# Initialisation of the norm statistics tile at the start of the second stage's vector block

A Trainium2 kernel in raw Bass, reviewed for correctness before it was run.

## The reference

~~~python
import jax, jax.numpy as jnp
from jax import lax
import numpy as np
D_MODEL = 2048
BATCH = 1
SEQ = 512
DEPTH = 1
DEC_BATCH = 8
DEC_SEQ = 16
PAST_LEN = 512
CHUNK = 64
CONV_DIM = 1024
CONV_WIDTH = 31
DN_HEADS = 8
DN_DK = 128
DN_DV = 128
DN_KEY = DN_HEADS * DN_DK
DN_VAL = DN_HEADS * DN_DV
DN_CONV_WIDTH = 4
DN_CONV_CH = 2 * DN_KEY + DN_VAL
N_BRANCH = 2
PEER_HEADS = 8
PEER_QDIM = 256
PEER_HALF = PEER_QDIM // 2
N_KEYS = 128
N_EXPERTS = N_KEYS * N_KEYS
PEER_TOPK = 16
PEER_BLOCK = 64
EPS = 1e-6
IN_SPLITS = (2 * CONV_DIM, DN_CONV_CH, DN_HEADS, DN_HEADS, DN_VAL, N_BRANCH * D_MODEL)
IN_DIM = sum(IN_SPLITS)
kernel_name = 'streaming_conv_gdn_peer'
def rms_norm(x, g):
    xf = x.astype(jnp.float32)
    y = xf * lax.rsqrt(jnp.mean(xf * xf, axis=-1, keepdims=True) + EPS)
    return (y * g.astype(jnp.float32)).astype(x.dtype)
def layer_norm(x, g, b):
    xf = x.astype(jnp.float32)
    mu = jnp.mean(xf, axis=-1, keepdims=True)
    var = jnp.mean(jnp.square(xf - mu), axis=-1, keepdims=True)
    y = (xf - mu) * lax.rsqrt(var + EPS)
    return (y * g.astype(jnp.float32) + b.astype(jnp.float32)).astype(x.dtype)
def l2_normalize(x):
    return x * lax.rsqrt(jnp.sum(x * x, axis=-1, keepdims=True) + EPS)
def causal_dwconv(x, prefix, w):
    xp = jnp.concatenate([prefix.astype(x.dtype), x], axis=1)
    y = lax.conv_general_dilated(xp, w[:, None, :].astype(x.dtype), window_strides=(1,), padding='VALID',
                                 dimension_numbers=('NWC', 'WIO', 'NWC'), feature_group_count=x.shape[-1])
    return y, xp[:, -(w.shape[0] - 1):]
def gated_delta_chunked(q, k, v, beta, g, s0, chunk):
    bsz, t_len, h, dk = q.shape
    dv = v.shape[-1]
    n_blk = t_len // chunk
    def blk(a):
        return jnp.swapaxes(a.reshape((bsz, n_blk, chunk) + a.shape[2:]), 2, 3)
    q, k, v, beta, g = blk(q), blk(k), blk(v), blk(beta), blk(g)
    G = jnp.cumsum(g, axis=-1)
    causal = jnp.tril(jnp.ones((chunk, chunk), bool))
    strict = jnp.tril(jnp.ones((chunk, chunk), bool), -1)
    decay = jnp.exp(jnp.where(causal, G[..., :, None] - G[..., None, :], -jnp.inf))
    kk = jnp.einsum('bnhid,bnhjd->bnhij', k, k)
    a_mat = jnp.where(strict, beta[..., :, None] * kk * decay, 0.0) + jnp.eye(chunk, dtype=jnp.float32)
    gam = jnp.exp(G)
    rhs = jnp.concatenate([beta[..., None] * v, (beta * gam)[..., None] * k], axis=-1)
    sol = lax.linalg.triangular_solve(a_mat, rhs, left_side=True, lower=True)
    u_blk, w_blk = sol[..., :dv], sol[..., dv:]
    qk = jnp.einsum('bnhid,bnhjd->bnhij', q, k) * decay
    qg = q * gam[..., None]
    kd = k * jnp.exp(G[..., -1:] - G)[..., None]
    gl = jnp.exp(G[..., -1])
    def step(s, inp):
        u_c, w_c, qk_c, qg_c, kd_c, gl_c = inp
        delta = u_c - jnp.einsum('bhck,bhkv->bhcv', w_c, s)
        o = jnp.einsum('bhck,bhkv->bhcv', qg_c, s) + jnp.einsum('bhij,bhjv->bhiv', qk_c, delta)
        s = gl_c[..., None, None] * s + jnp.einsum('bhck,bhcv->bhkv', kd_c, delta)
        return s, o
    xs = (jnp.moveaxis(u_blk, 1, 0), jnp.moveaxis(w_blk, 1, 0), jnp.moveaxis(qk, 1, 0),
          jnp.moveaxis(qg, 1, 0), jnp.moveaxis(kd, 1, 0), jnp.moveaxis(gl, 1, 0))
    s_fin, o = lax.scan(step, s0, xs)
    o = jnp.swapaxes(jnp.moveaxis(o, 0, 1), 2, 3).reshape(bsz, t_len, h, dv)
    return o, s_fin
def mixer(xn, conv_prev, dconv_prev, s_prev, w_in, conv_dw_w, conv_dw_b, conv_ln_g, conv_ln_b, conv_pw2,
          dn_conv_w, dn_a_log, dn_dt_bias, dn_norm_g, dn_w_o, w_out, chunk):
    bsz, t_len, _ = xn.shape
    f32 = jnp.float32
    pts = [sum(IN_SPLITS[:i + 1]) for i in range(len(IN_SPLITS) - 1)]
    glu, qkv, b_raw, a_raw, z, gates = jnp.split(xn @ w_in, pts, axis=-1)
    c_in = glu[..., :CONV_DIM] * jax.nn.sigmoid(glu[..., CONV_DIM:])
    c, conv_new = causal_dwconv(c_in, conv_prev, conv_dw_w)
    c = jax.nn.silu(layer_norm(c + conv_dw_b, conv_ln_g, conv_ln_b))
    y_conv = c @ conv_pw2
    qkv, dconv_new = causal_dwconv(qkv, dconv_prev, dn_conv_w)
    qkv = jax.nn.silu(qkv)
    q, k, v = jnp.split(qkv, [DN_KEY, 2 * DN_KEY], axis=-1)
    q = l2_normalize(q.reshape(bsz, t_len, DN_HEADS, DN_DK).astype(f32)) * (DN_DK ** -0.5)
    k = l2_normalize(k.reshape(bsz, t_len, DN_HEADS, DN_DK).astype(f32))
    v = v.reshape(bsz, t_len, DN_HEADS, DN_DV).astype(f32)
    beta = jax.nn.sigmoid(b_raw.astype(f32))
    g = -jnp.exp(dn_a_log.astype(f32)) * jax.nn.softplus(a_raw.astype(f32) + dn_dt_bias.astype(f32))
    o, s_new = gated_delta_chunked(q, k, v, beta, g, s_prev.astype(f32), chunk)
    o = o * lax.rsqrt(jnp.mean(o * o, axis=-1, keepdims=True) + EPS) * dn_norm_g.astype(f32)
    o = o * jax.nn.silu(z.reshape(bsz, t_len, DN_HEADS, DN_DV).astype(f32))
    y_dn = o.reshape(bsz, t_len, DN_VAL).astype(xn.dtype) @ dn_w_o
    g_conv, g_dn = jnp.split(jax.nn.sigmoid(gates), 2, axis=-1)
    out = (g_conv * y_conv + g_dn * y_dn) @ w_out
    return out, conv_new, dconv_new, s_new.astype(xn.dtype)
def peer(xn, w_q, sub_keys, u, v):
    bsz, t_len, d = xn.shape
    x2 = xn.reshape(-1, d)
    n = x2.shape[0]
    q = (x2 @ w_q).reshape(n, PEER_HEADS, 2, PEER_HALF)
    s = jnp.einsum('nhpd,hpkd->nhpk', q, sub_keys).astype(jnp.float32)
    s_top, i_top = lax.top_k(s, PEER_TOPK)
    cand = (s_top[:, :, 0, :, None] + s_top[:, :, 1, None, :]).reshape(n, PEER_HEADS, PEER_TOPK * PEER_TOPK)
    cand_idx = (i_top[:, :, 0, :, None] * N_KEYS + i_top[:, :, 1, None, :]).reshape(n, PEER_HEADS, PEER_TOPK * PEER_TOPK)
    s_fin, pos = lax.top_k(cand, PEER_TOPK)
    idx = jnp.take_along_axis(cand_idx, pos, axis=-1)
    gate = jax.nn.softmax(s_fin, axis=-1).astype(xn.dtype)
    n_blk = -(-n // PEER_BLOCK)
    pad = n_blk * PEER_BLOCK - n
    xp = jnp.pad(x2, ((0, pad), (0, 0))).reshape(n_blk, PEER_BLOCK, d)
    ip = jnp.pad(idx, ((0, pad), (0, 0), (0, 0))).reshape(n_blk, PEER_BLOCK, PEER_HEADS, PEER_TOPK)
    gp = jnp.pad(gate, ((0, pad), (0, 0), (0, 0))).reshape(n_blk, PEER_BLOCK, PEER_HEADS, PEER_TOPK)
    def block(args):
        xb, ib, gb = args
        hid = jnp.einsum('pd,phkd->phk', xb, u[ib])
        act = jax.nn.gelu(hid) * gb
        return jnp.einsum('phk,phkd->pd', act, v[ib])
    out = lax.map(block, (xp, ip, gp)).reshape(-1, d)[:n]
    return out.reshape(bsz, t_len, d)
def trunk(x, conv_st, dconv_st, dn_st, W, norm_final_g, chunk):
    new_c, new_dc, new_s = [], [], []
    for l in range(DEPTH):
        xn = rms_norm(x, W['norm_mix_g'][l])
        out, c_st, dc_st, s_st = mixer(xn, conv_st[l], dconv_st[l], dn_st[l], W['w_in'][l], W['conv_dw_w'][l],
                                       W['conv_dw_b'][l], W['conv_ln_g'][l], W['conv_ln_b'][l], W['conv_pw2'][l],
                                       W['dn_conv_w'][l], W['dn_a_log'][l], W['dn_dt_bias'][l], W['dn_norm_g'][l],
                                       W['dn_w_o'][l], W['w_out'][l], chunk)
        x = x + out
        x = x + peer(rms_norm(x, W['norm_ffn_g'][l]), W['peer_w_q'][l], W['peer_sub_keys'][l],
                     W['peer_u'][l], W['peer_v'][l])
        new_c.append(c_st)
        new_dc.append(dc_st)
        new_s.append(s_st)
    y = rms_norm(x, norm_final_g)
    return y, jnp.stack(new_c), jnp.stack(new_dc), jnp.stack(new_s)
def setup_inputs(seed: int = 0) -> dict:
    key = jax.random.key(seed)
    ks = jax.random.split(key, 32)
    f32 = jnp.float32
    def nrm(k, shape, s):
        return jax.random.normal(k, shape, f32) * s
    L = DEPTH
    dt = jnp.exp(jax.random.uniform(ks[13], (L, DN_HEADS), f32, np.log(1e-3), np.log(1e-1)))
    return {
        'x_prompt': nrm(ks[0], (BATCH, SEQ, D_MODEL), 1.0),
        'x_sample': nrm(ks[1], (DEC_BATCH, DEC_SEQ, D_MODEL), 1.0),
        'state_conformer_conv': nrm(ks[2], (L, DEC_BATCH, CONV_WIDTH - 1, CONV_DIM), 0.5),
        'state_delta_conv': nrm(ks[3], (L, DEC_BATCH, DN_CONV_WIDTH - 1, DN_CONV_CH), 1.0),
        'state_delta': nrm(ks[4], (L, DEC_BATCH, DN_HEADS, DN_DK, DN_DV), 0.1),
        'norm_mix_g': 1.0 + nrm(ks[5], (L, D_MODEL), 0.02),
        'w_in': nrm(ks[6], (L, D_MODEL, IN_DIM), D_MODEL ** -0.5),
        'conv_dw_w': nrm(ks[7], (L, CONV_WIDTH, CONV_DIM), CONV_WIDTH ** -0.5),
        'conv_dw_b': nrm(ks[8], (L, CONV_DIM), 0.02),
        'conv_ln_g': 1.0 + nrm(ks[9], (L, CONV_DIM), 0.02),
        'conv_ln_b': nrm(ks[10], (L, CONV_DIM), 0.02),
        'conv_pw2': nrm(ks[11], (L, CONV_DIM, D_MODEL), CONV_DIM ** -0.5),
        'dn_conv_w': nrm(ks[12], (L, DN_CONV_WIDTH, DN_CONV_CH), DN_CONV_WIDTH ** -0.5),
        'dn_a_log': jnp.log(jax.random.uniform(ks[14], (L, DN_HEADS), f32, 1.0, 16.0)),
        'dn_dt_bias': dt + jnp.log(-jnp.expm1(-dt)),
        'dn_norm_g': 1.0 + nrm(ks[15], (L, DN_DV), 0.02),
        'dn_w_o': nrm(ks[16], (L, DN_VAL, D_MODEL), DN_VAL ** -0.5),
        'w_out': nrm(ks[17], (L, D_MODEL, D_MODEL), D_MODEL ** -0.5),
        'norm_ffn_g': 1.0 + nrm(ks[18], (L, D_MODEL), 0.02),
        'peer_w_q': nrm(ks[19], (L, D_MODEL, PEER_HEADS * PEER_QDIM), D_MODEL ** -0.5),
        'peer_sub_keys': nrm(ks[20], (L, PEER_HEADS, 2, N_KEYS, PEER_HALF), PEER_HALF ** -0.5),
        'peer_u': nrm(ks[21], (L, N_EXPERTS, D_MODEL), D_MODEL ** -0.5),
        'peer_v': nrm(ks[22], (L, N_EXPERTS, D_MODEL), 0.5),
        'norm_final_g': 1.0 + nrm(ks[23], (D_MODEL,), 0.02),
    }
def reference(x_prompt, x_sample, state_conformer_conv, state_delta_conv, state_delta, norm_mix_g, w_in,
              conv_dw_w, conv_dw_b, conv_ln_g, conv_ln_b, conv_pw2, dn_conv_w, dn_a_log, dn_dt_bias, dn_norm_g,
              dn_w_o, w_out, norm_ffn_g, peer_w_q, peer_sub_keys, peer_u, peer_v, norm_final_g):
    W = {'norm_mix_g': norm_mix_g, 'w_in': w_in, 'conv_dw_w': conv_dw_w, 'conv_dw_b': conv_dw_b,
         'conv_ln_g': conv_ln_g, 'conv_ln_b': conv_ln_b, 'conv_pw2': conv_pw2, 'dn_conv_w': dn_conv_w,
         'dn_a_log': dn_a_log, 'dn_dt_bias': dn_dt_bias, 'dn_norm_g': dn_norm_g, 'dn_w_o': dn_w_o,
         'w_out': w_out, 'norm_ffn_g': norm_ffn_g, 'peer_w_q': peer_w_q, 'peer_sub_keys': peer_sub_keys,
         'peer_u': peer_u, 'peer_v': peer_v}
    bp = x_prompt.shape[0]
    dt_ = x_prompt.dtype
    zc = jnp.zeros((DEPTH, bp, CONV_WIDTH - 1, CONV_DIM), dt_)
    zdc = jnp.zeros((DEPTH, bp, DN_CONV_WIDTH - 1, DN_CONV_CH), dt_)
    zs = jnp.zeros((DEPTH, bp, DN_HEADS, DN_DK, DN_DV), dt_)
    y_prompt, pc, pdc, ps = trunk(x_prompt, zc, zdc, zs, W, norm_final_g, CHUNK)
    y_sample, sc, sdc, ss = trunk(x_sample, state_conformer_conv, state_delta_conv, state_delta, W,
                                  norm_final_g, x_sample.shape[1])
    return (y_prompt, y_sample, pc, pdc, ps, sc, sdc, ss)
_drawn_inputs = setup_inputs
def setup_inputs(seed=0):
    import zlib
    import numpy as np
    out = dict(_drawn_inputs(seed))
    spreads = {}
    factors = {'conv_ln_b': 8.201,
     'dn_norm_g': 9.749,
     'norm_final_g': 23.699,
     'conv_dw_b': 2.795,
     'conv_ln_g': 3.432,
     'norm_ffn_g': 2.727}
    for name, (base, spread) in spreads.items():
        noise = np.random.default_rng([zlib.crc32(name.encode()), seed]).standard_normal(out[name].shape)
        drawn = base * np.exp(spread * noise) if base else spread * noise
        out[name] = __import__('jax').numpy.asarray(drawn.astype(out[name].dtype))
    for name, factor in factors.items():
        out[name] = (out[name] * factor).astype(out[name].dtype)
    return out
~~~

## The kernel before

This version passed the check below.

Parts that the change does not touch are left out, as marked.

~~~python
from contextlib import ExitStack
import concourse.bass as bass
from concourse import mybir
P = 128
D = 2048
NP_TOK = 512
NB, NT = 8, 16
T = NP_TOK + NB * NT
TILES = T // P
PT = NP_TOK // P
KD = D // P
CONV = 1024
CW = 31
NC = CONV // P
H = 8
DCW = 4
PH = 8
TOPK = 16
NK = 128
NE = NK * NK
HP = 2 * PH
SLOTS = PH * TOPK
EPS = 1e-6
LEVELS = 7
OCW = 256
NOC = D // OCW
# ... lines 27 to 29 left out
ALU = mybir.AluOpType
ACT = mybir.ActivationFunctionType
X = mybir.AxisListType.X
PCOLS = {}
# ... lines 34 to 38 left out
PW = _o
IDENT, ONES, TRI_P, TRI_S, BLK_S, LEV0 = range(6)
NCONST = LEV0 + LEVELS
KINDS = ("q", "k", "v", "gate", "glu")
QPAD = NP_TOK + DCW - 1 + NB * (NT + DCW - 1)
CPAD = NP_TOK + CW - 1 + NB * (NT + CW - 1)
QLEN = QPAD - (DCW - 1)
CLEN = CPAD - (CW - 1)
DT = 3
TD = DT * P
GT = TILES - DT
ET = 4
CHUNKS = NK // ET
SPLIT = 2
WHOLE = ET - SPLIT
UNIT = 8 * P
NU = 2 * ET
GRP = SLOTS * GT // CHUNKS
GTOK = 48
SELW = (3 * DT + 2 * GT) * SLOTS
UW = 2 * UNIT
GB = 8
HT = T // 2
GLN, GTILE = 8, 6
NGU = H + 2 * KD
RAWMOVE = 2 * len(KINDS) * NC + 2 * GLN + 2
def build(nc, x_prompt, x_sample, consts, params, conv_prefix, dconv_prefix, state_in, w_ba, w_first, w_units,
          keys, ffn_g, final_g, peer_u, peer_v, u_units, v_units,
          y_prompt, y_sample, conv_new_p, dconv_new_p, state_new_p, conv_new_s, dconv_new_s, state_new_s):
    with ExitStack() as ctx:
        first = ctx.enter_context(ExitStack())
        def sb(name, shape, dt=F32):
            return first.enter_context(nc.sbuf_tensor(name, shape, dt))
        dram = {n: nc.dram_tensor(n, shape, F32, kind="Internal").ap() for n, shape in (
# ... lines 73 to 77 left out
        def sem(name):
            first_sems.append(first.enter_context(nc.semaphore(name)))
            return first_sems[-1]
        with ExitStack() as later:
            later.enter_context(nc.sbuf_tensor("first_const", [P, P], F32))
            alo = later.enter_context(nc.sbuf_tensor("alo", [P, 2 * SPLIT, TD], F32R))
        cst = ctx.enter_context(nc.sbuf_tensor("cst", [P, NCONST, P], F32))
        par = ctx.enter_context(nc.sbuf_tensor("par", [P, PW], F32))
        with ExitStack() as later:
            xhi, xlo = (later.enter_context(nc.sbuf_tensor(n, [P, KD, TD], F32R)) for n in ("xhi", "xlo"))
        CT, QT, VT, KT, XHI, XLO, TM = 0, 5120, 10240, 15360, 20480, 30720, 40960
        HW = 8 * P
        RING = 5
        with ExitStack() as later:
            later.enter_context(nc.sbuf_tensor("first_below_vt", [P, VT], F32))
            hi5, lo5 = (later.enter_context(nc.sbuf_tensor(n, [P, RING, HW], F32R)) for n in ("hi5", "lo5"))
            xhi1, xlo1 = (later.enter_context(nc.sbuf_tensor(n, [P, KD, T], F32R)) for n in ("xhi1", "xlo1"))
        with ExitStack() as later:
            later.enter_context(nc.sbuf_tensor("first_below_kt", [P, KT], F32))
            hi2, lo2 = (later.enter_context(nc.sbuf_tensor(n, [P, 2, HW], F32R)) for n in ("hi2", "lo2"))
        KEEP = 20480
        keep = ctx.enter_context(nc.sbuf_tensor("keep", [P, KEEP], F32))
        ps = [ctx.enter_context(nc.psum_tensor(f"ps{i}", [P, 1024], F32)) for i in range(4)]
        END = 49152
        MRING = 42680
# ... lines 103 to 155 left out
        NPROJ = 2 * len(KINDS) * NC
        raw_ld, hi_done, lo_done, unit_done = [sem(f"raw_ld{i}") for i in range(2)], sem("hi_done"), sem("lo_done"), sem("unit_done")
        TCOLS = [(0, slice(0, HT)), (512, slice(HT, T))]
# ... lines 159 to 165 left out
        CPB = TM + 3 * QPAD
        CACC = [CPB + CPAD, CPB + 2 * CPAD]
        QACC = [CPB + 3 * CPAD, CPB + 3 * CPAD + QPAD]
        SIG = QACC[1] + QPAD
        SQ = SIG + T
# ... lines 171 to 180 left out
        prefix_done["c"], cstate_out = (ctx.enter_context(nc.semaphore(n)) for n in ("prefix_done_c", "cstate_out"))
# ... lines 182 to 189 left out
        PSK = {"q": 0, "k": 1, "v": 2, "gate": 0, "glu": 1}
        SRC = {"q": 0, "k": 1}
# ... lines 192 to 204 left out
        LSQ = TM
        LMEAN = TM + 2 * T
        SLOT = [TM + 1024 * i for i in range(8)] + [CT + 2048, CT + 3072]
        kc, qc, vc, eb, qkd, atb, tb, ttb, xb, atl = (at(o, H, P) for o in SLOT)
        kq = at(SLOT[0], 2, H * P)
        ST = KT + 4 * HW
# ... lines 211 to 223 left out
        PER = 2 * 48
        NLAST = NGU - GLN - PT * GTILE
# ... lines 226 to 884 left out
        def _(v):
            v.memset(epsc[:], EPS)
            v.memset(at(pads["q"], DCW - 1), 0.0)
            v.memset(at(pads["k"], DCW - 1), 0.0)
# ... lines 889 to 893 left out
            def mean_square(t):
                v.wait_ge(ld_x[t], 16)
                v.tensor_tensor_reduce(out=at(CT, D), in0=xin[:, t, :], in1=xin[:, t, :], scale=1.0 / D, scalar=EPS,
                                       op0=ALU.mult, op1=ALU.add, accum_out=small[:, 8 + t:9 + t]).then_inc(msq, 1)
                v.wait_ge(root, t + 1)
# ... lines 899 to 953 left out
            NL = 3 * DCW - 3 + CW
# ... lines 955 to 1049 left out
            def delta(t, streams, w, tot, gsrc, bsrc, lk, cols):
# ... lines 1051 to 1122 left out
                lk(v.tensor_reduce(smalld[:, 152:160], eb, X, ALU.add))
                lk(v.tensor_scalar(smalld[:, 136:144], smalld[:, 152:160], 1.0 / P, EPS, ALU.mult, ALU.add))
                v.sem_inc(dd["oss"], 1)
                w(dd["oroot"], tot(1, 1))
# ... lines 1127 to 1158 left out
            with v.Fori(0, PT) as t:
                NLK = 18
# ... lines 1161 to 1206 left out
        class Stage:
# ... lines 1208 to 1211 left out
            def sb(self, name, shape, dt=F32):
                return self.mem.enter_context(nc.sbuf_tensor(f"{self.name}_{name}", shape, dt))
            def sem(self, name):
                self.sems.append(self.mem.enter_context(nc.semaphore(f"{self.name}_{name}")))
# ... lines 1216 to 1248 left out
        with ExitStack() as later:
            vlo = later.enter_context(nc.sbuf_tensor("vlo", [P, 2, 2 * SPLIT * P], F32R))
        sel = ctx.enter_context(nc.sbuf_tensor("sel", [P, SELW], F32))
        st = Stage("d")
        MN, EN, QN = KD, 2 * NOC, HP
        ring = [at(KT + i * D, UW) for i in range(2)]
        nsm = st.sb("nsm", [P, 4, TILES])
        iota_i, iota16 = st.sb("iota_i", [P, TOPK], mybir.dt.int32), st.sb("iota16", [P, TOPK])
        with ExitStack() as early:
            mhi, mlo = (early.enter_context(nc.sbuf_tensor(f"d_{n}", [P, KD, T], F32R)) for n in ("mhi", "mlo"))
            whi, wlo = (early.enter_context(nc.sbuf_tensor(f"d_{n}", [P, 2, UW], F32R)) for n in ("whi", "wlo"))
# ... lines 1260 to 1278 left out
        XC = -(-(VT - KD * TD) // TD)
# ... lines 1280 to 1289 left out
        NCAND = 5 * TOPK
        NS = TILES * TOPK
# ... lines 1292 to 1302 left out
        w_hi, w_lo, w_done, wo_mm, wo_add, xr_ld, g_ld = (
            st.sem(n) for n in ("w_hi", "w_lo", "w_done", "wo_mm", "wo_add", "xr_ld", "g_ld"))
        n_sq, n_root, n_rs, n_done, n_tr, n_hi, n_lo, spill_done, eps_set, xlo_free = (
            st.sem(n) for n in ("n_sq", "n_root", "n_rs", "n_done", "n_tr", "n_hi", "n_lo", "spill_done", "eps_set", "xlo_free"))
        x1_out = [st.sem(f"x1_out{t}") for t in range(TILES)]
        q_mm, key_ld, q_evac, s_mm, s_evac, tk_done, tk_link, sel_pre, sel_exp, iota_st, selected = (
# ... lines 1309 to 1312 left out
        TR_BANK = (3, 0, 3, 0, 3, 0, 1, 2, 3, 2)
        ADDED = NOC * TILES
# ... lines 1315 to 1355 left out
            sp.wait_ge(selected, 1)
        @block.tensor
        def _(pe, st=st):
            def branch(r, j):
                w3 = mring[r].rearrange("p (k c) -> p k c", c=P)
                x = of if j else cz
                for k in range(8):
                    for o, c in TCOLS:
                        m = pe.matmul(ps[2 * r + j][:, o:o + c.stop - c.start], w3[:, 8 * j + k, :], x[:, k, c], start=k == 0, stop=k == 7)
                return m
            for r in range(2):
                branch(r, 1)
            pe.wait_ge(cz_ld, 16)
            for r in range(2):
                branch(r, 0).then_inc(m_mm, 1)
            with pe.Fori(1, MN // 2) as i:
                for r in range(2):
                    st.count(pe, "pe", m_ld[r], 16 * i)
                    st.count(pe, "pe", mg_out, 2 * i + r - 1)
                    branch(r, 0)
                    branch(r, 1).then_inc(m_mm, 1)
            def weights(kh):
                return tuple(w[:, kh, :].rearrange("p (k c) -> p k c", k=8) for w in (whi, wlo))
            def high(t, kh, wh):
                for k in range(8):
                    for x in (mhi, mlo):
                        m = pe.matmul(oc_bank(t), x[:, 8 * kh + k, t * P:(t + 1) * P], wh[:, k, :], start=kh == 0 and k == 0 and x is mhi, stop=False)
            def low(t, kh, wl):
                for k in range(8):
                    m = pe.matmul(oc_bank(t), mhi[:, 8 * kh + k, t * P:(t + 1) * P], wl[:, k, :], start=False, stop=kh == 1 and k == 7)
                return m
            pe.sem_inc(w_done, 2)
            pe.wait_ge(m_lo, 8)
            pe.wait_ge(mg_out, MN)
            with pe.Fori(0, NOC - 1) as oc:
                for kh in range(2):
                    wh, wl = weights(kh)
                    st.count(pe, "pe", w_hi, 2 * oc + kh + 1)
                    if kh:
                        pe.wait_ge(m_lo, MN)
                    for t in range(TILES):
                        if kh == 0:
                            st.count(pe, "pe", wo_add, oc * TILES + t + 1)
                        high(t, kh, wh)
                    st.count(pe, "pe", w_lo, 2 * oc + kh + 1)
                    for t in range(TILES):
                        m = low(t, kh, wl)
                        if kh:
                            m.then_inc(wo_mm, 1)
                    if kh == 0:
                        m.then_inc(w_done, 1)
                    else:
                        st.count(pe, "pe", wo_mm, oc * TILES + TILES)
                        pe.sem_inc(w_done, 1)
            def transpose(t):
                pe.wait_ge(n_done, t + 1)
                for half in range(2):
                    n = 2 * t + half
                    if n == 1:
                        pe.wait_ge(wo_add, ADDED + 2)
                    elif n == 6:
                        pe.wait_ge(wo_add, ADDED + 4)
                    elif n == 7:
                        pe.wait_ge(wo_add, ADDED + 5)
                    elif n > 1:
                        pe.wait_ge(n_lo, n if n == 9 else n - 3 if n == 8 else n - 1)
                    for k in range(8):
                        kk = half * 8 + k
                        m = pe.transpose(ps[TR_BANK[n]][:, k * P:(k + 1) * P], x1[:, t, kk * P:(kk + 1) * P], ident)
                    m.then_inc(n_tr, 1)
            for t in range(TILES):
                pe.wait_ge(wo_add, (NOC - 1) * TILES + t + 1)
                for kh in range(2):
                    wh, wl = weights(kh)
                    pe.wait_ge(w_hi, EN - 1 + kh)
                    high(t, kh, wh)
                    pe.wait_ge(w_lo, EN - 1 + kh)
                    m = low(t, kh, wl)
                m.then_inc(wo_mm, 1)
                if t >= 2:
                    transpose(t - 2)
            transpose(3)
            pe.wait_ge(iota_st, 2)
            def scores(j, r):
                st.count(pe, "pe", q_evac, j + 1)
                st.count(pe, "pe", s_evac, j + 1)
                for t in range(TILES):
                    m = pe.matmul(ps[2 + r][:, t * P:(t + 1) * P], qh[:, t * P:(t + 1) * P],
                                  keyT[:, bass.ds(j, 1), :].rearrange("p a n -> p (a n)"), start=True, stop=True)
                m.then_inc(s_mm, 1)
            def query_rows(r, cols, k0, k1, lows):
                wh, wl = (w[:, r, :].rearrange("p (k c) -> p k c", c=P) for w in (whi, wlo))
                for k in range(k0, k1):
                    for w, x in ((wl, mhi),) if lows else ((wh, mhi), (wh, mlo)):
                        for o, c in cols:
                            m = pe.matmul(ps[r][:, o:o + c.stop - c.start], w[:, k, :], x[:, k, c],
                                          start=not lows and k == 0 and x is mhi, stop=lows and k == KD - 1)
                return m
            def query(i, r, first):
                j = 2 * i + r
                st.count(pe, "pe", w_hi, j + (EN + 1))
                if not first:
                    st.count(pe, "pe", q_evac, j - 1)
                query_rows(r, TCOLS, 0, 4, False)
                if first:
                    pe.wait_ge(key_ld, 16)
                scores(j - 1, 1 - r)
                query_rows(r, TCOLS, 4, KD, False)
                st.count(pe, "pe", w_lo, j + (EN + 1))
                query_rows(r, TCOLS, 0, KD, True).then_inc(q_mm, 1)
            pe.wait_ge(w_hi, EN + 1)
            pe.wait_ge(n_lo, 6)
            query_rows(0, TCOLS[:1], 0, KD, False)
            pe.wait_ge(w_lo, EN + 1)
            query_rows(0, TCOLS[:1], 0, KD, True)
            transpose(4)
            pe.wait_ge(n_lo, 2 * TILES)
            query_rows(0, TCOLS[1:], 0, KD, False)
            query_rows(0, TCOLS[1:], 0, KD, True).then_inc(q_mm, 1)
            query(0, 1, True)
            with pe.Fori(1, QN // 2) as i:
                for r in range(2):
                    query(i, r, False)
            scores(QN - 1, 1)
        @block.scalar
        def _(act, st=st):
            def merged(n):
                st.count(act, "act", mg_out, n + 1)
                act.activation(mhi[:, bass.ds(n, 1), :].rearrange("p a t -> p (a t)"), mrow, ACT.Copy).then_inc(m_hi, 1)
            def weight(m, r):
                st.count(act, "act", unit_ld[r], 8 * m + (16 - 8 * r))
                if type(m) is int:
                    act.wait_ge(m_mm, MN - 1 + r)
                st.count(act, "act", w_done, m + 1)
                act.activation(whi[:, r, :], ring[r], ACT.Copy).then_inc(w_hi, 1)
            with act.Fori(0, MN - 1) as n:
                merged(n)
            weight(0, 0)
            merged(MN - 1)
            weight(1, 1)
            with act.Fori(1, EN // 2) as i:
                for r in range(2):
                    weight(2 * i + r, r)
            def square(t):
                act.wait_ge(wo_add, ADDED + t + 1)
                act.activation(junk, x1[:, t, :], ACT.Square, accum_out=nsm[:, 0, t:t + 1]).then_inc(n_sq, 1)
                act.wait_ge(n_sq, t + 1)
                act.activation(nsm[:, 2, t:t + 1], nsm[:, 0, t:t + 1], ACT.Sqrt, bias=nsm[:, 1, 0:1], scale=1.0 / D).then_inc(n_root, 1)
            def high_rows(t):
                for half in range(2):
                    act.wait_ge(n_tr, 2 * t + half + 1)
                    act.activation(rows_of(mhi, t, half), ps8(TR_BANK[2 * t + half]), ACT.Copy).then_inc(n_hi, 1)
            def query_weight(j, r):
                st.count(act, "act", unit_ld[r], 8 * j + (8 * EN + 16 - 8 * r))
                if type(j) is int:
                    act.wait_ge(wo_mm, NOC * TILES)
                else:
                    st.count(act, "act", q_mm, j - 1)
                act.activation(whi[:, r, :], ring[r], ACT.Copy).then_inc(w_hi, 1)
            act.wait_ge(eps_set, 1)
            square(0)
            square(1)
            square(2)
            high_rows(0)
            square(3)
            high_rows(1)
            query_weight(0, 0)
            square(4)
            high_rows(2)
            high_rows(3)
            query_weight(1, 1)
            high_rows(4)
            act.sem_inc(s_evac, 2)
            for k in range(4):
                act.activation(piece(xhi, k), piece(mhi, k)[:, :, 0:TD], ACT.Copy)
            def exponent(h):
                st.count(act, "act", sel_pre, h + 1)
                act.activation(ex.rearrange("p t k -> p (t k)"), gate.rearrange("p t k -> p (t k)"), ACT.Exp).then_inc(sel_exp, 1)
            def scored(i, r, more):
                j = 2 * i + r
                st.count(act, "act", q_mm, j + 1)
                act.activation(qh.rearrange("p (a b) -> p a b", a=2), halves(ps[r][:]), ACT.Copy).then_inc(q_evac, 1)
                if more:
                    query_weight(2 * i + (r + 2), r)
                st.count(act, "act", s_mm, j + 1)
                st.count(act, "act", tk_done, j + 1)
                act.activation(sc[r].rearrange("p a b -> p (a b)"), ps[2 + r][:, 0:T], ACT.Copy).then_inc(s_evac, 1)
                if r == 0:
                    exponent(i)
            with act.Fori(0, QN // 2 - 1) as i:
                for r in range(2):
                    scored(i, r, True)
            for r in range(2):
                scored(QN // 2 - 1, r, False)
            act.activation(xlo[:, XC:KD, :], mlo[:, XC:KD, 0:TD], ACT.Copy)
            exponent(PH)
            act.wait_ge(xlo_free, 1)
            act.activation(xlo[:, XC // 2:XC, :], mlo[:, XC // 2:XC, 0:TD], ACT.Copy)
        @block.vector
        def _(v, st=st):
            v.memset(nsm[:], EPS).then_inc(eps_set, 1)
            with v.Fori(0, MN // 2) as i:
                for r in range(2):
                    n = 2 * i + r
                    st.count(v, "dve", gin_ld[r], 32 * i + 32)
                    st.count(v, "dve", m_mm, n + 1)
                    for j in range(2):
                        g3 = gin[r][:, j, :].rearrange("p (a b) -> p a b", a=2)
                        v.tensor_tensor(g3, g3, halves(ps[2 * r + j][:]), ALU.mult).then_inc(mg_t, 1)
                    st.count(v, "dve", mg_t, 4 * i + 2 * r + 2)
                    v.tensor_tensor(mrow, gin[r][:, 0, :], gin[r][:, 1, :], ALU.add).then_inc(mg_out, 1)
                    st.count(v, "dve", mg_out, n + 1)
                    st.count(v, "dve", m_hi, n + 1)
                    lo, hi = (w[:, bass.ds(n, 1), :].rearrange("p a t -> p (a t)") for w in (mlo, mhi))
                    v.tensor_tensor(lo, mrow, hi.bitcast(F32), ALU.subtract).then_inc(m_lo, 1)
                    st.count(v, "dve", m_lo, n + 1)
            v.sem_inc(wo_add, TILES)
            v.wait_ge(xr_ld, 32)
            def add(oc, t):
                st.count(v, "dve", wo_mm, oc * TILES + t + 1)
                part = x1[:, t, bass.ds(oc * OCW, OCW)]
                v.tensor_tensor(part, part, oc_bank(t), ALU.add).then_inc(wo_add, 1)
            with v.Fori(0, NOC - 1) as oc:
                for t in range(TILES):
                    add(oc, t)
            v.wait_ge(g_ld, 16)
            def norm(t):
                v.wait_ge(n_root, t + 1)
                v.reciprocal(nsm[:, 3, t:t + 1], nsm[:, 2, t:t + 1]).then_inc(n_rs, 1)
                v.wait_ge(n_rs, t + 1)
                v.wait_ge(x1_out[t], 16)
                v.scalar_tensor_tensor(x1[:, t, :], x1[:, t, :], nsm[:, 3, t:t + 1], gain, ALU.mult, ALU.mult).then_inc(n_done, 1)
            def low_rows(t):
                for half in range(2):
                    v.wait_ge(n_hi, 2 * t + half + 1)
                    v.tensor_tensor(rows_of(mlo, t, half), ps8(TR_BANK[2 * t + half]), rows_of(mhi, t, half).bitcast(F32), ALU.subtract).then_inc(n_lo, 1)
            add(NOC - 1, 0)
            for t in range(1, TILES):
                add(NOC - 1, t)
                norm(t - 1)
                if t >= 2:
                    low_rows(t - 2)
            norm(TILES - 1)
            low_rows(TILES - 2)
            low_rows(TILES - 1)
            v.sem_inc(tk_done, 2)
            v.memset(gate, 0.0).then_inc(sel_pre, 1)
            v.wait_ge(spill_done, 16)
            def top_half(h, q, link):
                st.count(v, "dve", s_evac, 2 * h + q + 3)
                for t in range(TILES):
                    ins = v.max(stop_[:, q, t, 0:8], sc[q][:, t, :])
                link(ins)
                for t in range(TILES):
                    v.max_index(itop_u[:, q, t, 0:8], stop_[:, q, t, 0:8], sc[q][:, t, :])
                    ins = v.match_replace(sc2[:, t, :], stop_[:, q, t, 0:8], sc[q][:, t, :], -3.0e38)
                link(ins)
                for t in range(TILES):
                    ins = v.max(stop_[:, q, t, 8:16], sc2[:, t, :])
                link(ins)
                for t in range(TILES):
                    ins = v.max_index(itop_u[:, q, t, 8:16], stop_[:, q, t, 8:16], sc2[:, t, :])
                link(ins)
                v.sem_inc(tk_done, 1)
            def candidates(link):
                v.tensor_copy(itop, itop_u)
                for o, a0, na, nb in ((0, 0, 2, 16), (32, 2, 2, 8), (48, 4, 4, 4), (64, 8, 8, 2)):
                    ins = v.tensor_tensor(cand[:, :, o:o + na * nb].rearrange("p t (a b) -> p t a b", a=na),
                                          stop_[:, 0, :, a0:a0 + na].unsqueeze(3).to_broadcast([P, TILES, na, nb]),
                                          stop_[:, 1, :, 0:nb].unsqueeze(2).to_broadcast([P, TILES, na, nb]), ALU.add)
                link(ins)
                pt = pos.rearrange("p (t k) -> p t k", t=TILES)
                for t in range(TILES):
                    ins = v.max(stf[:, t, 0:8], cand[:, t, :])
                link(ins)
                for t in range(TILES):
                    v.max_index(pt[:, t, 0:8], stf[:, t, 0:8], cand[:, t, :])
                    ins = v.match_replace(cand2[:, t, :], stf[:, t, 0:8], cand[:, t, :], -3.0e38)
                link(ins)
                for t in range(TILES):
                    ins = v.max(stf[:, t, 8:16], cand2[:, t, :])
                link(ins)
                for t in range(TILES):
                    ins = v.max_index(pt[:, t, 8:16], stf[:, t, 8:16], cand2[:, t, :])
                link(ins)
            def expert(h, link):
                v.tensor_tensor(gate, stf, stf[:, :, 0:1].to_broadcast([P, TILES, TOPK]), ALU.subtract).then_inc(sel_pre, 1)
                v.tensor_scalar(group, pos, 4, None, ALU.logical_shift_right)
                link(v.tensor_scalar(full, pos, 15, 16, ALU.bitwise_and, ALU.bitwise_or))
                link(v.tensor_tensor(wide, full, group, ALU.logical_shift_left))
                v.tensor_scalar(digit[:, 0, :], wide, 5, None, ALU.logical_shift_right)
                link(v.tensor_scalar(narrow, wide, 31, None, ALU.bitwise_and))
                link(v.tensor_tensor(narrow, narrow, group, ALU.logical_shift_right))
                link(v.tensor_scalar(digit[:, 1, :], narrow, 15, None, ALU.bitwise_and))
                link(v.tensor_copy(digitf, digit))
                for q in range(2):
                    ins = v.tensor_tensor(oh[q], iota16[:].unsqueeze(1).to_broadcast([P, NS, TOPK]),
                                          digitf[:, q, :].unsqueeze(2).to_broadcast([P, NS, TOPK]), ALU.is_equal)
                link(ins)
                for q in range(2):
                    o4 = oh[q].rearrange("p (t k) a -> p t k a", t=TILES)
                    ins = v.tensor_tensor(o4, o4, itop[:, q].unsqueeze(2).to_broadcast([P, TILES, TOPK, TOPK]), ALU.mult)
                link(ins)
                for q in range(2):
                    ins = v.tensor_reduce(got[:, q, :], oh[q], X, ALU.add)
                link(ins)
            def store(h, link):
                st.count(v, "dve", sel_exp, h + 2)
                slots = bass.ds(h * TOPK, TOPK)
                g3 = got.rearrange("p q (t k) -> p q t k", t=TILES)
                for q in range(2):
                    v.tensor_copy(chosen[:, q, :, slots], g3[:, q, 0:DT, :])
                v.scalar_tensor_tensor(gidx[:, :, slots], g3[:, 0, DT:, :], float(NK), g3[:, 1, DT:, :], ALU.mult, ALU.add)
                link(v.tensor_reduce(red, ex, X, ALU.add))
                link(v.reciprocal(red, red))
                v.tensor_tensor(chosen[:, 2, :, slots], ex[:, 0:DT, :], red[:, 0:DT].unsqueeze(2).to_broadcast([P, DT, TOPK]), ALU.mult)
                link(v.tensor_tensor(ggate[:, :, slots], ex[:, DT:, :], red[:, DT:].unsqueeze(2).to_broadcast([P, GT, TOPK]), ALU.mult))
            with v.Fori(0, PH) as h:
                n = [0]
                def link(ins):
                    n[0] += 1
                    ins.then_inc(tk_link, 1)
                    st.count(v, "dve", tk_link, h * NHL + n[0])
                NHL = 2 * 4 + 5 + 9 + 3
                top_half(h, 0, link)
                top_half(h, 1, link)
                candidates(link)
                expert(h, link)
                store(h, link)
                assert n[0] == NHL, n[0]
            v.sem_inc(xlo_free, 1)
            v.tensor_copy(xlo[:, 0:XC // 2, :], mlo[:, 0:XC // 2, 0:TD]).then_inc(selected, 1)
        @block.gpsimd
        def _(pool, st=st):
            pool.iota(iota_i[:], pattern=[[1, TOPK]], base=0, channel_multiplier=0).then_inc(iota_st, 1)
            pool.wait_ge(iota_st, 1)
            pool.tensor_copy(iota16[:], iota_i[:]).then_inc(iota_st, 1)
            with pool.Fori(0, EN // 2) as i:
                for r in range(2):
                    st.count(pool, "pool", w_hi, 2 * i + r + 1)
                    st.count(pool, "pool", w_done, 2 * i + r + 1)
                    pool.tensor_tensor(wlo[:, r, :], ring[r], whi[:, r, :].bitcast(F32), ALU.subtract).then_inc(w_lo, 1)
            with pool.Fori(0, QN // 2) as i:
                for r in range(2):
                    st.count(pool, "pool", w_hi, 2 * i + (EN + r + 1))
                    pool.tensor_tensor(wlo[:, r, :], ring[r], whi[:, r, :].bitcast(F32), ALU.subtract).then_inc(w_lo, 1)
        st.end()
        def sb2(name, shape, dt=F32):
            return ctx.enter_context(nc.sbuf_tensor(name, shape, dt))
        def sem2(name):
            return ctx.enter_context(nc.semaphore(name))
        whi, wlo = sb2("whi", [P, 2, UNIT], F32R), sb2("wlo", [P, 2, UNIT], F32R)
        aT = sb2("aT", [P, 2 * WHOLE, TD])
        ahi, vhi = sb2("ahi", [P, 2 * SPLIT, TD], F32R), sb2("vhi", [P, 2, 2 * SPLIT * P], F32R)
        rows2 = keep[:, 2 * KD * TD:2 * KD * TD + 2 * GT * D]
        x1g = rows2[:, 0:GT * D].rearrange("p (t d) -> p t d", t=GT)
        xg = rows2[:, GT * D:2 * GT * D].rearrange("p (t d) -> p t d", t=GT)
        chosen2 = sel[:, 0:3 * DT * SLOTS].rearrange("p (a s) -> p a s", s=SLOTS)
        gidx2 = sel[:, 3 * DT * SLOTS:(3 * DT + GT) * SLOTS].rearrange("p (a s) -> p a s", s=SLOTS).bitcast(U32)
        ggate2 = sel[:, (3 * DT + GT) * SLOTS:].rearrange("p (a s) -> p a s", s=SLOTS)
        gbuf, hbuf = sb2("gbuf", [P, 2, TD]), sb2("hbuf", [P, 2, TD])
        work = sb2("work", [P, KD * TD + 4 * D + 4 * UNIT])
        def wk(off, *dims):
            n = 1
            for d in dims:
                n *= d
            w = work[:, off:off + n]
            if len(dims) == 2:
                w = w.rearrange("p (a b) -> p a b", a=dims[0])
            return w
        ROWS, RAW = KD * TD, KD * TD + 4 * D
        accT = wk(0, KD, TD)
        urow = [wk(ROWS + i * D, D) for i in range(2)]
        vrow = [wk(ROWS + (2 + i) * D, D) for i in range(2)]
        uraw = [wk(RAW + i * UNIT, UNIT) for i in range(2)]
        vraw = [wk(RAW + (2 + i) * UNIT, UNIT) for i in range(2)]
        stage = [wk(0, NK, GTOK), wk(ROWS + D, NK, GTOK)]
        oneh = [[wk(RAW + (2 * (1 - i) + q) * GB * NK, GB, NK) for q in range(2)] for i in range(2)]
        selT = wk(ROWS, 3, TD)
        PRE = 4
        pre = [rows2[:, i * UNIT:(i + 1) * UNIT] for i in range(PRE)]
        fin_dense = keep[:, 0:DT * D].rearrange("p (t d) -> p t d", t=DT)
        fin_gain, fin_junk = keep[:, DT * D:(DT + 1) * D], keep[:, (DT + 1) * D:(DT + 2) * D]
        fin_eps = sb2("fin_eps", [P, 1])
        iota_i2, iota_k = sb2("iota_i2", [P, NK], mybir.dt.int32), sb2("iota_k", [P, NK])
        cur_u, cur_v = sb2("cur_u", [P, 2, GRP // 2], U32), sb2("cur_v", [P, 2, GRP // 2], U32)
        hid, act_w, act_w2 = (sb2(n, [P, GRP]) for n in ("hid", "act_w", "act_w2"))
        fin_small = sb2("fin_small", [P, 3, TILES])
        pace2 = {e: sem2(f"pace2_{e}") for e in ("sp", "act", "pe", "dve", "pool")}
        def wait_count(eng, name, s, v):
            eng.wait_ge(s, v)
            eng.sem_inc(pace2[name], 1)
        xg_ld, x1g_ld, iota_ready = sem2("xg_ld"), sem2("x1g_ld"), sem2("iota_ready")
        pre_ld, g0_ld, g_mul = [sem2(f"pre_ld{i}") for i in range(PRE)], sem2("g0_ld"), sem2("g_mul")
        sel_tr, sel_cp, oh_key, oh_row, oh_done, g_mm, g_evac = (
            sem2(n) for n in ("sel_tr", "sel_cp", "oh_key", "oh_row", "oh_done", "g_mm", "g_evac"))
        g_out = [sem2("g_out0"), sem2("g_out1")]
        un_ld, vn_ld, gt_ld = ([sem2(f"{n}{i}") for i in range(2)] for n in ("un_ld", "vn_ld", "gt_ld"))
        hi_done, lo_done, unit_free, v_mm = (sem2(n) for n in ("hi_done", "lo_done", "unit_free", "v_mm"))
        gelu_done, a_done, v_add, zeroed = (sem2(n) for n in ("gelu_done", "a_done", "v_add", "zeroed"))
        a_mul, a_hi, vhi_done, vlo_done = (sem2(n) for n in ("a_mul", "a_hi", "vhi_done", "vlo_done"))
# ... lines 1757 to 1764 left out
        NBB = GTOK // GB
        NGG = TD // GTOK
        HALF = CHUNKS // GT
        gidx_all = sel[:, 3 * DT * SLOTS:(3 * DT + GT) * SLOTS].bitcast(U32)
        ggate_all = sel[:, (3 * DT + GT) * SLOTS:]
        NQ = NGG * NBB
        HALVES = NGG // 2
        LAST = CHUNKS - 1
# ... lines 1773 to 1792 left out
        FIN_ORDER = [DT, *range(DT), DT + 1]
# ... lines 1794 to 2043 left out
        def _(v):
            v.memset(fin_small[:], 0.0)
            v.memset(fin_eps[:], EPS).then_inc(f_eps, 1)
            v.wait_ge(sel_tr, 1)
            for a in range(3):
# ... lines 2049 to 2200 left out
            LASTV = CHUNKS + 1
# ... lines 2202 to 2221 left out
        def _(pool):
# ... lines 2223 to 2230 left out
            QG = GRP // 2
# ... lines 2232 to 2276 left out
def kernel(**inp):
# ... lines 2278 to 2331 left out
    args = [nc.dram_tensor(k, v.shape, F32, kind="ExternalInput").ap() for k, v in arrays.items()]
    args += [nc.dram_tensor(f"out_{k}", s, F32, kind="ExternalOutput").ap() for k, s in outs.items()]
# ... lines 2334 to 2347 left out
~~~

## The change

The small tile `nsm` holds the sum of squares, the epsilon bias, the square root and the reciprocal for the second RMS norm. The change zeroes the whole tile and then writes EPS only into row 1, which the Sqrt activation reads as its bias. The accumulator row therefore starts at zero instead of EPS. The ScalarE block still starts its squares on the same `eps_set` semaphore.

~~~diff
--- before.py
+++ after.py
@@ -1552,9 +1552,10 @@
             act.wait_ge(xlo_free, 1)
             act.activation(xlo[:, XC // 2:XC, :], mlo[:, XC // 2:XC, 0:TD], ACT.Copy)
         @block.vector
         def _(v, st=st):
-            v.memset(nsm[:], EPS).then_inc(eps_set, 1)
+            v.memset(nsm[:], 0.0)
+            v.memset(nsm[:, 1, :], EPS).then_inc(eps_set, 1)
             with v.Fori(0, MN // 2) as i:
                 for r in range(2):
                     n = 2 * i + r
                     st.count(v, "dve", gin_ld[r], 32 * i + 32)
~~~

## The check

The check is the build for the chip, then a run in the instruction-level simulator with its race detector on. The run must end, and the outputs must be finite and agree with the reference within bounds. The ways it can end:

A. it passes
B. a data race: two accesses to the same memory (SBUF, PSUM or DRAM) that nothing orders, a PSUM bank conflict among them
C. a semaphore race: a wait that different increments can meet, or an increment or clear that is not ordered with a wait and can change what the wait sees
D. deadlock or hang: instructions wait on each other for ever, whether the build finds the cycle, the simulator stops, or the run times out
E. NaN or inf turns up in an output or on the way
F. wrong values: finite, but they differ from the reference by more than the check allows
G. a read of memory that was never written or still holds another tile's data, or an access out of bounds
H. the build refuses the kernel: no space, an operand or instruction that the hardware rules do not allow, or a check of the builder such as low-precision accumulation
I. the chip stops the program with an error

## The review, before the run

The change touches only `nsm`, shape `[P, 4, TILES]`, and the increment of `eps_set`. Everything else matches the version that passed.

**Rows of `nsm`.** ScalarE writes row 0 as `accum_out=nsm[:, 0, t:t + 1]` and reads it for the Sqrt. Row 1 is the bias `nsm[:, 1, 0:1]`. ScalarE writes row 2. VectorE writes row 3 with `v.reciprocal`. The new values suit these uses: row 0 starts at 0.0, row 1 is EPS, and rows 2 and 3 are overwritten before they are read. All four rows are initialised, so there is no NaN and no read of unwritten memory.

**Numerics.** The old start value of 1e-6 in row 0 was negligible against a sum of squares over 2048 elements. It would matter only if the accumulator adds to what is already there. The new start is at least as close to the reference. If both memsets land in program order, the values are right.

**`eps_set` count.** There is one increment, now on the second memset, and one wait, `act.wait_ge(eps_set, 1)`. No loop is involved, so the count still matches and no hang follows.

**ScalarE against the first memset.** That memset carries no increment of its own. The kernel already relies on a later VectorE completion covering earlier ones: `for t in range(TILES): ins = v.max(...)` followed by `link(ins)` waits only on the last instruction. So the wait on the second memset should also cover the first, and ScalarE's writes to row 0 come after both.

**VectorE's later write to row 3.** `v.wait_ge(n_root, t + 1)` precedes it. That wait follows ScalarE's square and root, which follow `eps_set`, so it is ordered.

**The two memsets against each other.** This place deserves the least trust.

- `v.memset(nsm[:], 0.0)` writes 4 × TILES = 20 fp32 values per partition.
- `v.memset(nsm[:, 1, :], EPS)` rewrites elements 5 to 9 of those 20. This is a write-after-write on the same bytes.
- The first memset increments nothing, and no `v.wait_ge` stands between the two. Program order on one queue is the only thing separating them.

The Trainium skill's VectorE page says that the drain between VectorE instructions is not a data-visibility fence, and that it does not make a same-engine read-after-write safe. The measured hazard there is read-after-write. In-order writes would probably land correctly on silicon.

A detector that wants the first access complete before the second starts would still report the pair. The previous version used one memset and had no such pair.

Nearby VectorE code is careful. `link` puts an increment and a wait after each dependent step. `v.wait_ge(n_rs, t + 1)` guards a tiny same-engine result. The final stage keeps `fin_eps` as a separate tensor from `fin_small`, so its two adjacent memsets do not overlap. The first stage's visible memsets go to separate places, `epsc` and the pads. No visible pair of VectorE instructions overwrites the same bytes without a wait between them.

TensorE does accumulate into one bank without waits, but that is the accumulation path of a different engine. It does not show that overlapping VectorE writes are accepted.

**Build.** `nsm[:, 1, :]` is a plain `[P, TILES]` fp32 SBUF slice that steps one row per partition. It is a legal memset output and adds no space. PSUM and DMA are not involved.

The question is whether unsynchronised overlapping writes from one engine count as a race. The missing wait makes that the likelier result. The main alternative is that the detector accepts same-engine writes in program order, and then the run passes.

Chances: A 0.37, B 0.58, C 0.01, D 0.01, E 0.005, F 0.01, G 0.005, H 0.005, I 0.005.

Forecast: B.

## The result

The version failed with a data race.

~~~text
RaceCondition: Single-core race (core 0)
WRITE(d_nsm) without proper synchronization with prior op WRITE(d_nsm) which is DVE instruction #900, but this WRITE is only synchronized with DVE instructions through #899.
Prior Instruction I-8934 : DVE Memset out=[dt.float32@d_nsm_set:[[20, 128], [1, 20]]] mode=Const constant=0 
Current Instruction I-8935 : DVE Memset out=[dt.float32@d_nsm_set+5:[[20, 128], [1, 5]]] mode=Const constant=897988541  update:S[d_eps_set]++1
~~~

## The repair

A later version passed the same check. Against the failing version:

~~~diff
--- before.py
+++ after.py
@@ -1506,19 +1506,19 @@
                     act.wait_ge(n_tr, 2 * t + half + 1)
                     act.activation(rows_of(mhi, t, half), ps8(TR_BANK[2 * t + half]), ACT.Copy).then_inc(n_hi, 1)
             def query_weight(j, r):
                 st.count(act, "act", unit_ld[r], 8 * j + (8 * EN + 16 - 8 * r))
                 if type(j) is int:
                     act.wait_ge(wo_mm, NOC * TILES)
                 else:
                     st.count(act, "act", q_mm, j - 1)
                 act.activation(whi[:, r, :], ring[r], ACT.Copy).then_inc(w_hi, 1)
-            act.wait_ge(eps_set, 1)
+            act.wait_ge(eps_set, 2)
             square(0)
             square(1)
             square(2)
             high_rows(0)
             square(3)
             high_rows(1)
             query_weight(0, 0)
             square(4)
             high_rows(2)
@@ -1547,19 +1547,19 @@
                     scored(i, r, True)
             for r in range(2):
                 scored(QN // 2 - 1, r, False)
             act.activation(xlo[:, XC:KD, :], mlo[:, XC:KD, 0:TD], ACT.Copy)
             exponent(PH)
             act.wait_ge(xlo_free, 1)
             act.activation(xlo[:, XC // 2:XC, :], mlo[:, XC // 2:XC, 0:TD], ACT.Copy)
         @block.vector
         def _(v, st=st):
-            v.memset(nsm[:], 0.0)
+            v.memset(nsm[:, 0, :], 0.0).then_inc(eps_set, 1)
             v.memset(nsm[:, 1, :], EPS).then_inc(eps_set, 1)
             with v.Fori(0, MN // 2) as i:
                 for r in range(2):
                     n = 2 * i + r
                     st.count(v, "dve", gin_ld[r], 32 * i + 32)
                     st.count(v, "dve", m_mm, n + 1)
                     for j in range(2):
                         g3 = gin[r][:, j, :].rearrange("p (a b) -> p a b", a=2)
                         v.tensor_tensor(g3, g3, halves(ps[2 * r + j][:]), ALU.mult).then_inc(mg_t, 1)
~~~

## Which parts matter

Each of these was run through the same check:

- only the part of the repair at lines 1515 to 1515 (from `act.wait_ge(eps_set, 1)`) of the failing version: failed with a data race, as before
- only the part of the repair at lines 1556 to 1556 (from `v.memset(nsm[:], 0.0)`) of the failing version: passed the check

## Why

`TILES` is 5, since `T` is 512 + 8 × 16 = 640 and `P` is 128, so `nsm` holds 4 × 5 = 20 fp32 values per partition. The failing version fills it with two VectorE instructions:

- `v.memset(nsm[:], 0.0)` writes elements 0 to 19 and increments nothing.
- `v.memset(nsm[:, 1, :], EPS).then_inc(eps_set, 1)` writes elements 5 to 9.

Elements 5 to 9 are written twice, and nothing stands between the two instructions. No wait orders them, because the first memset signals no semaphore and no other instruction stands between the two to signal one.

The tool message shows exactly this pair. The prior instruction is the memset with `constant=0` over `[1, 20]`. The current one starts at `d_nsm_set+5`, covers `[1, 5]`, and carries `update:S[d_eps_set]++1`. Its constant 897988541 is the bit pattern of 1e-6 in fp32.

The detector counts the prior write as DVE instruction #900 and finds the current write synchronised only through #899. Being next in the same queue did not count as an order between two writes of the same bytes. The version before the change had a single memset and so had no such pair.

**The repair.** The line that removes the fault is `v.memset(nsm[:, 0, :], 0.0).then_inc(eps_set, 1)`. The first memset now writes elements 0 to 4 and the second still writes 5 to 9, so they share no byte. This cures the conflict; it does not hide it, since there is no longer a pair to order. Rows 2 and 3 lose their initial value. That is harmless: ScalarE's Sqrt writes row 2 before `v.reciprocal` reads it, and the reciprocal writes row 3 before `scalar_tensor_tensor` reads it. The run of this part alone passed.

The other line, `act.wait_ge(eps_set, 2)`, does not remove the fault: the run of that part alone failed with the same race. Without the repair's memset line, `eps_set` would reach only 1, so a wait for 2 could not be met. That run was stopped by the race first.

With the memset line alone, ScalarE still waits for `eps_set` at 1, which the first memset already satisfies. The run passed all the same, and the code gives a reason. `square(0)` also waits for `wo_add` at `ADDED + 1` = 8 × 5 + 1 = 41. The `v.sem_inc(wo_add, TILES)` gives 5 and the seven trips of the `oc` loop give 35. The 41st increment comes from `add(NOC - 1, 0)`, far behind both memsets in the VectorE stream. That wait also orders the bias write before the Sqrt that reads it. Raising the wait to 2 makes the line say what it means, but the check did not need it.

**Not settled.** The passing part both narrows the memset and adds its increment, and no run separates the two. By the message the narrowing is what matters; narrowing without the increment is not run. Keeping the full memset and putting a semaphore wait between the two instructions should also order them; that is not run either.

## On a chip

No harm on a chip is shown: the VectorE page of the Trainium skill measures stale same-engine reads after writes without a semaphore, but reports no misordered same-engine writes. By the code, the worst outcome of a reversed order would be a zero in place of EPS in the Sqrt bias, which is negligible beside the mean square of ordinary rows. The objection is therefore mainly the checker's, as far as this evidence goes.

## The review in hindsight

The review named the fault and the letter. The deciding step was to count the elements each memset writes, "rewrites elements 5 to 9 of those 20", and to note that "The first memset increments nothing, and no `v.wait_ge` stands between the two." It then declined to read program order on one queue as an order the detector accepts. It backed this with the kernel's own habit of placing `link` and `n_rs` waits between dependent VectorE steps.

It also refused a tempting counterexample: TensorE's repeated writes into one bank without waits say nothing about overlapping VectorE writes.

No real flaw shows. The review could have added that `act.wait_ge(wo_add, ADDED + t + 1)` already orders ScalarE behind both memsets. That would have confined the suspicion fully to the pair inside VectorE, and it gives a reason why the memset line alone passed.

## What to carry to other kernels

When one initialisation is split into "clear everything, then set a part", check whether the two writes share bytes. In this run the race detector did not accept program order alone as an order between two adjacent overlapping writes on the VectorE queue. Give the writes disjoint slices, as the passing version does, and check that every element that is read is still written first. When an increment is added to a semaphore, recount each of its waits, and check what other wait already covers the consumer.
